# A change to a kernel

A Trainium2 kernel in raw Bass for eight cores. Each change is traced through the code before it is run; then its result is given, and at the end why.

## The inputs

From the reference program:

~~~python
D_MODEL = 1024
BATCH = 16
SEQ = 2048
DEPTH = 2
ATT_WIDTH = D_MODEL // 2
HEAD_DIM = 128
ATT_HEADS = ATT_WIDTH // HEAD_DIM
ROT_DIM = HEAD_DIM // 4
ROPE_THETA = 500000.0
MOBA_BLOCK = 256
MOBA_TOPK = 3
Q_CHUNK = 128
POOL_WIDTH = D_MODEL // 2
POOL_WINDOWS = (2, 4, 8, 16)
POOL_GROUPS = len(POOL_WINDOWS)
POOL_GROUP_W = POOL_WIDTH // POOL_GROUPS
EVEN_IN = 4 * ATT_WIDTH + 2 * POOL_WIDTH
S5_WIDTH = D_MODEL // 2
S5_GROUP_IN = 16
S5_GROUPS = S5_WIDTH // S5_GROUP_IN
S5_STATE = 64
CONV_WIDTH = D_MODEL // 2
CONV_K = 31
ODD_IN = 2 * S5_WIDTH + 3 * CONV_WIDTH
N_EVEN = (DEPTH + 1) // 2
N_ODD = DEPTH // 2
EPS = 1e-6
NEG = -1e30
def setup_inputs(seed: int = 0) -> dict:
    key = jax.random.key(seed)
    ks = jax.random.split(key, 24)
    nrm = jax.random.normal
    f32 = jnp.float32
    D = D_MODEL
    x = nrm(ks[0], (BATCH, SEQ, D), f32)
    pre_norm_g = 1.0 + 0.05 * nrm(ks[1], (DEPTH, D), f32)
    post_norm_g = 1.0 + 0.05 * nrm(ks[2], (DEPTH, D), f32)
    e_w_in = nrm(ks[3], (N_EVEN, D, EVEN_IN), f32) * D ** -0.5
    e_pool_w = nrm(ks[4], (N_EVEN, POOL_GROUPS, POOL_GROUP_W, POOL_GROUP_W), f32) * POOL_GROUP_W ** -0.5
    e_pool_scale = 1.0 + 0.05 * nrm(ks[5], (N_EVEN, POOL_WIDTH), f32)
    e_w_out = nrm(ks[6], (N_EVEN, ATT_WIDTH + POOL_WIDTH, D), f32) * (ATT_WIDTH + POOL_WIDTH) ** -0.5
    o_w_in = nrm(ks[7], (N_ODD, D, ODD_IN), f32) * D ** -0.5
    n_idx = jnp.arange(S5_STATE, dtype=f32)
    o_lam_re = -0.5 + 0.01 * nrm(ks[8], (N_ODD, S5_GROUPS, S5_STATE), f32)
    o_lam_im = math.pi * n_idx[None, None, :] + 0.01 * nrm(ks[9], (N_ODD, S5_GROUPS, S5_STATE), f32)
    o_log_dt = jax.random.uniform(ks[10], (N_ODD, S5_GROUPS), f32, math.log(1e-3), math.log(1e-1))
    o_b_re = nrm(ks[11], (N_ODD, S5_GROUPS, S5_STATE, S5_GROUP_IN), f32) * (2.0 * S5_GROUP_IN) ** -0.5
    o_b_im = nrm(ks[12], (N_ODD, S5_GROUPS, S5_STATE, S5_GROUP_IN), f32) * (2.0 * S5_GROUP_IN) ** -0.5
    o_c_re = nrm(ks[13], (N_ODD, S5_GROUPS, S5_GROUP_IN, S5_STATE), f32) * (2.0 * S5_STATE) ** -0.5
    o_c_im = nrm(ks[14], (N_ODD, S5_GROUPS, S5_GROUP_IN, S5_STATE), f32) * (2.0 * S5_STATE) ** -0.5
    o_d = nrm(ks[15], (N_ODD, S5_WIDTH), f32)
    o_glu_w = nrm(ks[16], (N_ODD, S5_WIDTH, 2 * S5_WIDTH), f32) * S5_WIDTH ** -0.5
    o_glu_b = 0.01 * nrm(ks[17], (N_ODD, 2 * S5_WIDTH), f32)
    o_dw = nrm(ks[18], (N_ODD, CONV_K, CONV_WIDTH), f32) * CONV_K ** -0.5
    o_ln_g = 1.0 + 0.05 * nrm(ks[19], (N_ODD, CONV_WIDTH), f32)
    o_ln_b = 0.01 * nrm(ks[20], (N_ODD, CONV_WIDTH), f32)
    o_pw = nrm(ks[21], (N_ODD, CONV_WIDTH, CONV_WIDTH), f32) * CONV_WIDTH ** -0.5
    o_w_out = nrm(ks[22], (N_ODD, S5_WIDTH + CONV_WIDTH, D), f32) * (S5_WIDTH + CONV_WIDTH) ** -0.5
    return {"x": x, "pre_norm_g": pre_norm_g, "post_norm_g": post_norm_g,
            "e_w_in": e_w_in, "e_pool_w": e_pool_w, "e_pool_scale": e_pool_scale, "e_w_out": e_w_out,
            "o_w_in": o_w_in, "o_lam_re": o_lam_re, "o_lam_im": o_lam_im, "o_log_dt": o_log_dt,
            "o_b_re": o_b_re, "o_b_im": o_b_im, "o_c_re": o_c_re, "o_c_im": o_c_im, "o_d": o_d,
            "o_glu_w": o_glu_w, "o_glu_b": o_glu_b, "o_dw": o_dw, "o_ln_g": o_ln_g, "o_ln_b": o_ln_b,
            "o_pw": o_pw, "o_w_out": o_w_out}
~~~

## The kernel

This version passes the check below. Parts that the changes do not touch are left out, as marked.

~~~python
import math
from contextlib import ExitStack
import numpy as np
import concourse.bass as bass
import concourse.mybir as mybir
from concourse.bass_utils import run_bass_kernel_spmd
F32 = mybir.dt.float32
BF16 = mybir.dt.bfloat16
I32 = mybir.dt.int32
ALU = mybir.AluOpType
AF = mybir.ActivationFunctionType
AX = mybir.AxisListType
# ... lines 13 to 80 left out
def build():
# ... lines 82 to 109 left out
    tab_d = dr("tab_scratch", [16, 128, 2, 256], "Internal")
    cw_d = dr("cw_scratch", [32, 128, 640], "Internal", BF16)
    cd = {k: dr("c_" + k, list(s)) for k, s in CONST_SHAPES.items()}
    with ExitStack() as top:
# ... lines 114 to 135 left out
        Y = sbt(top, "Y", [128, 4096], F32)
        R8t = sbt(top, "R8", [128, 9408], F32)
        R8 = R8t[:, :]
# ... lines 139 to 166 left out
        a_s, a_p, a_pv, a_ln, a_ri, a_ot, a_ga = [sem("a_" + k) for k in ("s", "p", "pv", "ln", "ri", "ot", "ga")]
        o_g, o_mm, o_sq, o_ad, o_rt, o_tm, o_x = [sem("o_" + k) for k in ("g", "mm", "sq", "ad", "rt", "tm", "x")]
        o_xr, o_st = [sem(f"o_xr{i}") for i in range(4)], [sem(f"o_st{i}") for i in range(4)]
        p_ld, p_ld1, p_sc, p_dve, p_pool, p_br, p_wc, p_K, p_wv, p_kmm, p_gtr, p_wr, p_cw, p_tabst, p_blst = [
# ... lines 171 to 204 left out
        def loadl1(e, name, b):
# ... lines 206 to 208 left out
            if name == "glu":
                dst, src = t[:, :, :].rearrange("p k n -> p (k n)").rearrange("p (k n) -> p k n", k=4), o_glu_w
            elif name == "pw":
                dst, src = t[:, 0:4, :], o_pw
            elif name in cols:
                dst, src = t[:], o_w_in[:, cols[name] * 512:(cols[name] + 1) * 512]
            else:
                hf = int(name[2])
                dst, src = t[:], o_w_out[:, hf * 512:(hf + 1) * 512]
            e.dma_start(out=dst, in_=src.rearrange("(k p) n -> p k n", p=128)).then_inc(w_ld[j % 3], 16)
        NP = 80
        def l1_stats(e, j, tt):
# ... lines 221 to 225 left out
            else:
                e.wait_ge(o_x, 16 + tt + 1)
            if tt >= 4:
                e.wait_ge(y_tr, o - 3)
            src = xn[tt % 4] if j else tm[tt % 4]
            e.activation(out=hn[tt % 4], in_=src, func=AF.Square, accum_out=nst[:, c0:c0 + 1]).then_inc(n_sq, 1)
# ... lines 232 to 235 left out
        def l1_scale(e, j, tt):
            e.wait_ge(y_rt, 16 * j + tt + 1)
            src = xn[tt % 4] if j else tm[tt % 4]
            e.scalar_tensor_tensor(out=hn[tt % 4], in0=src, scalar=nst[:, 4 * tt + 2:4 * tt + 3], in1=g1[:], op0=ALU.mult, op1=ALU.mult).then_inc(y_hb, 1)
# ... lines 240 to 294 left out
        def out_store(e, r, tt):
            e.wait_ge(o_x, 16 * r + tt + 1)
# ... lines 297 to 325 left out
        def out_add(e, r, tt):
            e.wait_ge(o_tm, 16 * r + tt + 1)
            e.wait_ge(o_xr[tt % 4], 16 * (4 * r + tt // 4 + 1))
            e.tensor_tensor(out=tm[tt % 4], in0=tm[tt % 4], in1=xr[tt % 4], op=ALU.add).then_inc(o_x, 1)
        def layer0(block):
            scale = 1.0 / math.sqrt(HD)
            items = [(qc, hp, kt) for qc in range(4) for hp in range(2) for kt in range(4 * qc + 4)]
            hf = hT[:, :, :].rearrange("p k t -> p (k t)").bitcast(F32)
            hbf = hb2[:, :].bitcast(F32)
            r8 = Region(R8)
            E, PT = r8.bf("E", 8, 128), [r8.bf(f"PT{i}", 2, 512) for i in range(3)]
            ropeC, Mrow = r8.f("ropeC", SEQ)[0:32, :], r8.bf("Mrow", SEQ)
            selall, stab = r8.f("selall", 8, 4, 32), r8.f("stab", 1024)
            onesm, poolw = r8.bf("onesm", 4, 128), r8.bf("poolw", 4, 128)
            gm, top8 = r8.f("gm", 4, 8, 8), r8.f("top8", 4, 8, 8)
            trineg, p32 = r8.bf("trineg", 128), r8.bf("p32", 128)
            kb32, kbar, kmx, pscale = r8.f("kb32", 4, 8), r8.bf("kbar", 4, 8), r8.f("kmx", 8), r8.f("pscale", 4)
            negmask, biasfix, rcnt = r8.f("negmask", 64), r8.f("biasfix", 64), r8.f("rcnt", 64)
            xs = [xb[:, 0, :], xb[:, 1, :]] + [Y[:, i * 1024:(i + 1) * 1024] for i in range(4)]
            r1 = [Y[0:32, 0:512], Y[0:32, 512:1024]]
            r2 = [Y[0:32, 1024:1536], Y[0:32, 1536:2048]]
            qn = Y[:, 0:2048]
            ub = [Y[:, 0:528], Y[:, 528:1056]]
            lev = [Y[:, 1056:1584], Y[:, 1584:2112]]
            mt = [Y[:, 2112:2368].bitcast(BF16), Y[:, 2368:2624].bitcast(BF16)]
            ev = [Y[:, 2624:3136], Y[:, 3136:3648]]
            sqt = [Y[:, 2624:3136].bitcast(BF16).rearrange("p (h t) -> p h t", h=2), Y[:, 3136:3648].bitcast(BF16).rearrange("p (h t) -> p h t", h=2)]
            ot, rinv = Y[:, 2048:3072].rearrange("p (u q) -> p u q", u=2), Y[:, 3072:3584]
            ropeS = xb[0:32, :, :].rearrange("p a n -> p (a n)")
            wrow = Y[:, 0:640].bitcast(BF16).rearrange("p (g n) -> p g n", g=32)
            cwt = [Y[:, 640 + i * 640:1280 + i * 640].bitcast(BF16).rearrange("p (g n) -> p g n", g=2) for i in range(2)]
            mI = Y[:, 1920:1936]
            su = Region(hf)
            PW, bb, bn = su.f("PW", 2, 16, 16), su.f("bb", 2, 16, 16), su.f("bn", 16, 16)
            crB, ciB, scn = su.f("crB", 16, 16), su.f("ciB", 16, 16), su.f("scn", 2, 256)
            over = su.off
            brep, G, CA = su.f("brep", 2, 4, 128), su.f("G", 2, 4, 128), su.f("CA", 2, 4, 16, 9)
            w1, w2 = su.f("w1", 1024), su.f("w2", 1024)
            Kall = su.bf("Kall", 8, 16, 8)
            su.off = over
            xj, ang, uu, rr = su.f("xj", 16, 16), su.f("ang", 2, 256), su.f("uu", 2, 256), su.f("rr", 2, 256)
            ui = su.f("ui", 2, 256).bitcast(I32)
            mg, h1, h2, brB, biB = [su.f(k, 16, 16) for k in ("mg", "h1", "h2", "brB", "biB")]
            sv = Region(hbf)
            toep = sv.bf("toep", 8, 16, 8)
            lrB, liB, dtB, jtab, dtv, x1, th, nr, den, fr, fi = [sv.f(k, 16) for k in ("lrB", "liB", "dtB", "jtab", "dtv", "x1", "th", "nr", "den", "fr", "fi")]
            q1, q2, mS = sv.f("q1", 2, 16), sv.f("q2", 2, 16), sv.f("mS", 8)
            blq = xb[:, :, :].rearrange("p a n -> p (a n)").bitcast(BF16).rearrange("p (a n) -> p a n", a=4)
            wv4 = blq[:, :, 0:512].rearrange("p a (g r m) -> p a g r m", g=2, r=2)
            wc4 = blq[:, :, 512:1024].rearrange("p a (g r m) -> p a g r m", g=2, r=2)
# ... lines 376 to 385 stand in the diff
            loads3 = ((crB, o_cre_B), (ciB, o_cim_B), (brB, o_bre_B), (biB, o_bim_B))
            W = ["v", "q", "k", "ga", "pu", "gb", "wo0", "wo1"]
            def wtile(name, b):
                return wr[(8 * b + W.index(name)) % 3]
            def w_ready(e, name, b):
                j = 8 * b + W.index(name)
                e.wait_ge(w_ld[j % 3], 16 * (j // 3 + 1))
            def norm_slot(call, tt):
                return tt % 6 if call == 0 else tt % 2
            def norm_used(call, tt):
                return tt // 6 + 1 if call == 0 else 3 + tt // 2 + 1
            @block.vector
            def _(e):
                def scale_rows(call, tt):
                    i, o = norm_slot(call, tt), 16 * call + tt
                    e.wait_ge(n_rt, o + 1)
                    e.scalar_tensor_tensor(out=hb[tt % 2], in0=xs[i], scalar=nst[:, 4 * tt + 2:4 * tt + 3], in1=gt[:], op0=ALU.mult, op1=ALU.mult).then_inc(n_hb, 1)
                def turn(call, tt):
                    e.wait_ge(n_tr, 16 * call + tt + 1)
                    e.tensor_copy(out=hT[:, :, tt * 128:(tt + 1) * 128], in_=psb[:, :].rearrange("p (k t) -> p k t", k=8)).then_inc(n_ht, 1)
                def rope(b):
                    def tail(q):
                        c, r = q % 4, q % 2
                        e.wait_ge(i_rot, 32 * b + q + 1)
                        if q >= 2:
                            e.wait_ge(i_rp, 32 * b + q - 1)
                        e.tensor_tensor(out=r2[r], in0=psf[2 + r][0:32, :], in1=ropeS[:, c * 512:(c + 1) * 512], op=ALU.mult).then_inc(i_r2, 1)
                    e.wait_ge(i_c, 80)
                    e.wait_ge(i_rs, 16 * (b + 1))
                    if b:
                        e.wait_ge(o_x, 16 * b)
                    for q in range(32):
                        c = q % 4
                        if q >= 1:
                            tail(q - 1)
                        e.wait_ge(i_qk, 32 * b + q + 1)
                        if q >= 2:
                            e.wait_ge(i_rp, 32 * b + q - 1)
                        e.tensor_tensor(out=r1[q % 2], in0=psf[4 + (16 + q) % 3][0:32, :], in1=ropeC[:, c * 512:(c + 1) * 512], op=ALU.mult).then_inc(i_dve, 1)
                    tail(31)
                def bounds(b):
                    e.wait_ge(i_rp, 32 * (b + 1))
                    if b:
                        e.wait_ge(a_gt, b)
                    for h in range(4):
                        e.tensor_reduce(out=kb32[:, h, :], in_=qkT[:, 4 + h, :].rearrange("p (n s) -> p n s", s=256), axis=AX.X, op=ALU.add).then_inc(a_kx, 1)
                        e.wait_ge(a_nm, 8 * b + h + 1)
# ... lines 433 to 441 left out
                def choose(b):
# ... lines 443 to 446 left out
                    e.tensor_tensor(out=gm, in0=psf[1][:, 0:256].rearrange("p (h i n) -> p h i n", h=4, i=8),
                                    in1=negmask[:, :].rearrange("p (i n) -> p i n", i=8).unsqueeze(1).broadcast_to([128, 4, 8, 8]), op=ALU.add).then_inc(a_sel, 1)
# ... lines 449 to 453 left out
                    e.tensor_tensor(out=gm, in0=gm, in1=top8[:, :, :, 2:3].broadcast_to([128, 4, 8, 8]), op=ALU.is_ge).then_inc(a_sel, 1)
# ... lines 455 to 457 left out
                    if b == 0:
                        e.wait_ge(p_pool, 1)
                    e.tensor_tensor(out=selall[:, :, :, 0:8].rearrange("p i h n -> p h i n"), in0=gm,
                                    in1=biasfix[:, :].rearrange("p (i n) -> p i n", i=8).unsqueeze(1).broadcast_to([128, 4, 8, 8]), op=ALU.add).then_inc(a_sel, 1)
                def rows(b):
                    e.wait_ge(a_selT, b + 1)
                    e.wait_ge(a_st, 2 * (b + 1))
                    for hf in range(2):
                        e.tensor_tensor(out=Mrow[:, 1024 + hf * 512:1536 + hf * 512], in0=psf[hf][:], in1=stab[:, hf * 512:(hf + 1) * 512], op=ALU.subtract).then_inc(a_mrd, 1)
                def pools(b):
                    ch = 44 * b
                    e.wait_ge(a_mr, b + 1)
                    for q in range(16):
# ... lines 471 to 479 left out
                        src = u
                        for lv in range(g + 1):
                            sh = 1 << lv
                            lo = 2 * sh
                            if lv:
                                e.wait_ge(i_ch, ch)
                            e.tensor_tensor(out=lev[lv % 2][:, lo:528], in0=src[:, lo:528], in1=src[:, lo - sh:528 - sh], op=ALU.add).then_inc(i_ch, 1)
                            ch += 1
                            src = lev[lv % 2]
# ... lines 489 to 492 left out
                        ins = e.scalar_tensor_tensor(out=mi, in0=src[:, 16:528], scalar=1.0 / w, in1=u[:, 16:528], op0=ALU.mult, op1=ALU.subtract)
                        if c == 0:
                            e.tensor_tensor(out=src[:, 0:16], in0=src[:, 16:32], in1=rcnt[:, g * 16:(g + 1) * 16], op=ALU.mult).then_inc(i_ch, 1)
                            ch += 1
                            e.wait_ge(i_ch, ch)
                            ins = e.tensor_tensor(out=mi[:, 0:16], in0=src[:, 0:16], in1=u[:, 16:32], op=ALU.subtract)
# ... lines 499 to 502 left out
                def tt_(o, x, y, op):
                    e.wait_ge(p_dve, n[0])
                    e.tensor_tensor(out=o, in0=x, in1=y, op=op).then_inc(p_dve, 1)
                    n[0] += 1
                def ts_(o, x, sc1, op0):
                    e.wait_ge(p_dve, n[0])
                    e.tensor_scalar(out=o, in0=x, scalar1=sc1, scalar2=None, op0=op0).then_inc(p_dve, 1)
                    n[0] += 1
                def cp_(o, x):
                    e.wait_ge(p_dve, n[0])
                    e.tensor_copy(out=o, in_=x).then_inc(p_dve, 1)
                    n[0] += 1
                def pj(t):
                    return t.unsqueeze(2).broadcast_to([128, 16, 16])
                s3 = scn[:, 0, :].rearrange("p (a j) -> p a j", a=16)
                c3 = scn[:, 1, :].rearrange("p (a j) -> p a j", a=16)
                def setup_angles():
                    e.wait_ge(p_ld, 16 * 9)
                    e.wait_ge(p_sc, 2)
                    tt_(x1, lrB, dtv, ALU.mult)
                    tt_(th, liB, dtv, ALU.mult)
                    jb = jtab.unsqueeze(1).broadcast_to([128, 16, 16])
                    tt_(xj, pj(x1), jb, ALU.mult)
                    at["xj"] = n[0]
                    tt_(ang[:, 0, :].rearrange("p (a j) -> p a j", a=16), pj(th), jb, ALU.mult)
                    ts_(ang[:, 1, :], ang[:, 0, :], math.pi / 2, ALU.add)
                    ts_(uu, ang, 1.0 / (2 * math.pi), ALU.mult)
                    cp_(ui, uu)
                    cp_(uu, ui)
                    e.wait_ge(p_dve, n[0])
                    e.scalar_tensor_tensor(out=rr, in0=uu, scalar=-2 * math.pi, in1=ang, op0=ALU.mult, op1=ALU.add).then_inc(p_dve, 1)
                    n[0] += 1
                    at["rr"] = n[0]
                    tt_(q1[:, 0, :], lrB, lrB, ALU.mult)
                    tt_(q1[:, 1, :], liB, liB, ALU.mult)
                    tt_(den, q1[:, 0, :], q1[:, 1, :], ALU.add)
                    e.wait_ge(p_dve, n[0])
                    e.reciprocal(out=den, in_=den).then_inc(p_dve, 1)
                    n[0] += 1
                def setup_input():
                    e.wait_ge(p_sc, 4)
                    e.wait_ge(p_ld1, 64)
                    tt_(PW[:, 0, :, :], mg, c3, ALU.mult)
                    tt_(PW[:, 1, :, :], mg, s3, ALU.mult)
                    cp_(rho[:], mg[:, :, 15])
                    ar, ai = PW[:, 0, :, 6], PW[:, 1, :, 6]
                    ts_(nr, ar, -1.0, ALU.add)
                    tt_(q1[:, 0, :], nr, lrB, ALU.mult)
                    tt_(q1[:, 1, :], ai, liB, ALU.mult)
                    tt_(q2[:, 0, :], ai, lrB, ALU.mult)
                    tt_(q2[:, 1, :], nr, liB, ALU.mult)
                    tt_(fr, q1[:, 0, :], q1[:, 1, :], ALU.add)
                    tt_(fr, fr, den, ALU.mult)
                    tt_(fi, q2[:, 0, :], q2[:, 1, :], ALU.subtract)
                    tt_(fi, fi, den, ALU.mult)
                    tt_(h1, brB, pj(fr), ALU.mult)
                    tt_(h2, biB, pj(fi), ALU.mult)
                    tt_(bb[:, 0, :, :], h1, h2, ALU.subtract)
                    tt_(h1, biB, pj(fr), ALU.mult)
                    tt_(h2, brB, pj(fi), ALU.mult)
                    tt_(bb[:, 1, :, :], h1, h2, ALU.add)
                    ts_(bn, bb[:, 1, :, :], -1.0, ALU.mult)
                    at["bb"] = n[0]
                def prod(dst_r, dst_i, xr_, xi, q, j0, nj):
                    A_ = slice(4 * q, 4 * q + 4)
                    w1_, w2_ = [w[:, 0:64 * nj].rearrange("p (a i j) -> p a i j", a=4, i=16) for w in (w1, w2)]
                    pr = PW[:, 0, A_, j0:j0 + nj].unsqueeze(2).broadcast_to([128, 4, 16, nj])
                    pi_ = PW[:, 1, A_, j0:j0 + nj].unsqueeze(2).broadcast_to([128, 4, 16, nj])
                    br = xr_[:, A_, :].unsqueeze(3).broadcast_to([128, 4, 16, nj])
                    bi = xi[:, A_, :].unsqueeze(3).broadcast_to([128, 4, 16, nj])
                    tt_(w1_, br, pr, ALU.mult)
                    tt_(w2_, bi, pi_, ALU.mult)
                    tt_(dst_r, w1_, w2_, ALU.subtract)
                    tt_(w1_, br, pi_, ALU.mult)
                    tt_(w2_, bi, pr, ALU.mult)
                    tt_(dst_i, w1_, w2_, ALU.add)
                def setup_ca(q):
                    if q:
                        e.wait_ge(p_kmm, 2 * q)
                        e.wait_ge(p_wc, 4 * q)
                    prod(CA[:, 0], CA[:, 1], crB, ciB, q, 7, 9)
                    at["ca", q] = n[0]
                def setup_g(q):
                    if q:
                        e.wait_ge(p_gtr, 2 * q)
# ... lines 588 to 622 stand in the diff
                        e.wait_ge(p_blst, 32 * q)
                    ts_(toep, Kall, mS[:, 0:1], ALU.mult)
                    for s in range(1, 8):
                        e.wait_ge(p_dve, n[0])
                        e.scalar_tensor_tensor(out=toep[:, :, :, s:8], in0=Kall[:, :, :, 0:8 - s], scalar=mS[:, s:s + 1], in1=toep[:, :, :, s:8],
                                               op0=ALU.mult, op1=ALU.add).then_inc(p_dve, 1)
                        n[0] += 1
                    at["T", q] = n[0]
                def setup_dve():
                    setup_angles()
                    setup_input()
                    for q in range(4):
                        setup_ca(q)
# ... lines 636 to 642 stand in the diff
                        qc, hp, kt = items[n]
                        pi = 2 * qc + hp
                        if n % 5 == 2:
                            scale_rows(1, n // 5)
                        if kt == 4 * qc + 3:
                            e.wait_ge(a_pv, n + 1)
                            e.wait_ge(*((a_ga, 2 * pi) if pi else (i_gp, 16)))
                            for u in range(2):
                                e.tensor_tensor(out=ot[:, u, :], in0=psf[4 + u][:], in1=gaT[:, 2 * hp + u, qc * 512:(qc + 1) * 512], op=ALU.mult).then_inc(a_ot, 1)
                        if n % 5 == 4:
                            turn(1, n // 5)
                def output(b):
                    if b == 0:
                        e.wait_ge(o_g, 16)
                    else:
                        e.wait_ge(y_g, 16)
                        e.wait_ge(p_tabst, 64)
                    e.wait_ge(a_ga, 16 * (b + 1))
                    for tt in range(16):
                        out_scale(e, b, tt)
                        if b == 1:
                            if tt >= 3:
                                l1_ht(e, 0, tt - 3)
                            if tt >= 1:
                                l1_scale(e, 0, tt - 1)
                    if b == 1:
                        l1_ht(e, 0, 13)
                        l1_scale(e, 0, 15)
                        l1_ht(e, 0, 14)
                        l1_ht(e, 0, 15)
                e.wait_ge(s_const, 16)
                e.tensor_copy(out=identb[:], in_=identf[:]).then_inc(s_const, 1)
                e.wait_ge(n_g, 16)
                for tt in range(16):
                    scale_rows(0, tt)
                    if tt:
                        turn(0, tt - 1)
                turn(0, 15)
                for b in range(NB):
                    rope(b)
                    bounds(b)
                    choose(b)
                    pools(b)
                    if b == 0:
                        attend()
                    else:
                        setup_dve()
                    output(b)
            @block.sync
            def _(e):
                e.dma_start(out=identf[:], in_=cd["ident"][:, :]).then_inc(s_const, 16)
                e.dma_start(out=gt[:], in_=pre_g[0:1, :].partition_broadcast(128)).then_inc(n_g, 16)
                def xload(call, tt):
                    i = norm_slot(call, tt)
                    e.dma_start(out=xs[i], in_=x_d[call, tt * 128:(tt + 1) * 128, :]).then_inc(nx_ld[i], 16)
                def rope_s():
                    e.dma_start(out=ropeS, in_=cd["ropeS"][:, :]).then_inc(i_rs, 16)
                for tt in range(16):
                    if tt == 2:
                        w_ready(e, "v", 0)
                    elif tt >= 6:
                        e.wait_ge(n_hb, tt - 5)
                    xload(0, tt)
                    if tt == 5:
                        e.dma_start(out=ropeC, in_=cd["ropeC"][:, :]).then_inc(i_c, 16)
                        e.dma_start(out=pscale, in_=e_pool_scale[:, :]).then_inc(i_c, 16)
                        e.dma_start(out=rcnt, in_=cd["rcnt"][:, :]).then_inc(i_c, 16)
                        e.dma_start(out=negmask, in_=cd["negmask"][:, :]).then_inc(i_c, 16)
                        e.dma_start(out=biasfix, in_=cd["biasfix"][:, :]).then_inc(i_c, 16)
                e.wait_ge(n_hb, 16)
                rope_s()
                e.wait_ge(i_r2, 32)
                def cwstore(n):
                    e.wait_ge(p_cw, 2 * n + 2)
                    e.dma_start(out=cw_d[2 * n:2 * n + 2].rearrange("g p n -> p g n"), in_=cwt[n % 2]).then_inc(p_cwst[n % 2], 16)
                for tt in range(16):
                    if tt >= 2:
                        e.wait_ge(n_hb, 16 + tt - 1)
                    xload(1, tt)
                    if tt >= 3:
                        cwstore(tt - 3)
                for n in range(13, 16):
                    cwstore(n)
                e.wait_ge(n_hb, 32)
                rope_s()
                e.dma_start(out=gt[:], in_=post_g[0:1, :].partition_broadcast(128)).then_inc(o_g, 16)
                e.wait_ge(i_gb, 16)
                for i in range(2):
                    e.wait_ge(p_cwst[i], 16 * 8)
                e.wait_ge(a_pv, NP)
                e.wait_ge(n_tr, 32)
                for dst, src in loads:
                    e.dma_start(out=dst, in_=src[:, :]).then_inc(p_ld, 16)
                residuals(e, 0)
                for dst, src in ((dS, o_dS), (glub, o_glub), (lng, o_lng), (lnb, o_lnb)):
                    e.dma_start(out=dst[:], in_=src[:, :]).then_inc(p_ld, 16)
                e.wait_ge(i_mm, 192)
                for dst, src in loads3:
                    e.dma_start(out=dst, in_=src[:, :, :]).then_inc(p_ld1, 16)
# ... lines 742 to 755 stand in the diff
                residuals(e, 1)
            @block.gpsimd
            def _(e):
                cols = {"v": 2, "q": 0, "k": 1, "ga": 3, "pu": 4, "gb": 5}
                def loadw(name, b):
                    j = order.index((0, name, b))
                    if name in cols:
                        src = e_w_in[:, cols[name] * 512:(cols[name] + 1) * 512]
                    else:
                        hf = int(name[2])
                        src = e_w_out[:, hf * 512:(hf + 1) * 512]
                    e.dma_start(out=wr[j % 3][:], in_=src.rearrange("(k p) n -> p k n", p=128)).then_inc(w_ld[j % 3], 16)
                loadw("v", 0)
                e.wait_ge(n_hb, 8)
                loadw("q", 0)
                e.dma_start(out=onesb[:], in_=cd["ones"][:, :]).then_inc(a_cp, 16)
                e.dma_start(out=p32, in_=cd["p32"][:, :]).then_inc(i_cp, 16)
                e.wait_ge(n_hb, 13)
                loadw("k", 0)
                e.memset(selall, 0.0).then_inc(p_pool, 1)
                e.dma_start(out=onesm, in_=cd["onesm"][:, :, :]).then_inc(a_cp, 16)
                e.dma_start(out=poolw, in_=e_pool_w.rearrange("g c d -> c g d")).then_inc(a_cp, 16)
                e.dma_start(out=trineg, in_=cd["trineg"][:, :]).then_inc(a_cp, 16)
                e.dma_start(out=E, in_=cd["esel"][:, :, :]).then_inc(a_cp, 16)
                for b in range(NB):
                    mm = 96 * b
                    for q in range(32):
                        j, c, r = q // 4, q % 4, q % 2
                        e.wait_ge(i_r2, 32 * b + q + 1)
                        e.tensor_tensor(out=qkT[0:32, j, c * 512:(c + 1) * 512], in0=r1[r], in1=r2[r], op=ALU.add).then_inc(i_rp, 1)
                        if q == 0:
                            e.wait_ge(i_mm, mm + 16)
                            loadw("ga", b)
                        elif q == 16:
                            e.wait_ge(i_mm, mm + 32)
                            loadw("pu", b)
                    e.wait_ge(i_mm, mm + 48)
                    loadw("gb", b)
                    e.wait_ge(i_mm, mm + 64)
                    loadw("wo0", b)
                    for q in range(16):
                        g, c = pool_at[q]
                        if q == 15:
                            e.wait_ge(i_mm, mm + 96)
                            loadw("wo1", b)
                        e.wait_ge(i_gb, 16 * b + q + 1)
                        x = gbT[:, g, c * 512:(c + 1) * 512]
                        e.tensor_tensor(out=x, in0=ev[q % 2], in1=x, op=ALU.mult).then_inc(i_gp, 1)
                    if b + 1 < NB:
                        loadw("v", b + 1)
                    if b == 0:
                        e.wait_ge(i_gb, 16)
                        e.dma_start(out=wrow, in_=o_wrow[:, :, :]).then_inc(p_wr, 16)
                        e.dma_start(out=mI, in_=cd["maskI"][:, :]).then_inc(p_wr, 16)
                    else:
                        loadl1(e, "su", 0)
# ... lines 812 to 817 stand in the diff
                        g = [gaT[:, 2 * hp + u, qc * 512:(qc + 1) * 512] for u in range(2)]
# ... lines 819 to 831 stand in the diff
                            for _ in range((2, 4, 4, 8, 8, 6, 0, 0)[pi]):
                                n = cg // 2
                                if n >= 2:
                                    e.wait_ge(p_cwst[n % 2], 16 * (n // 2))
                                e.tensor_tensor(out=cwt[n % 2][:, cg % 2, :].rearrange("p (d i r) -> p d i r", d=5, i=16),
                                                in0=wrow[:, cg, :].rearrange("p (d r) -> p d r", d=5).unsqueeze(2).broadcast_to([128, 5, 16, 8]),
                                                in1=mI.unsqueeze(1).unsqueeze(3).broadcast_to([128, 5, 16, 8]), op=ALU.mult).then_inc(p_cw, 1)
                                cg += 1
                    for tt in range(16):
                        out_add(e, b, tt)
                    if b + 1 < NB:
                        e.wait_ge(o_mm, 16 * (b + 1))
                        loadw("q", b + 1)
                        loadw("k", b + 1)
            @block.tensor
            def _(e):
                def tr(call, tt):
                    e.wait_ge(n_hb, 16 * call + tt + 1)
                    if call + tt == 0:
                        e.wait_ge(s_const, 17)
                    if call or tt:
                        e.wait_ge(n_ht, 16 * call + tt)
                    for k in range(8):
                        ins = e.transpose(out=psb[:, k * 128:(k + 1) * 128], in_=hb[tt % 2][:, k * 128:(k + 1) * 128], identity=identb[:])
                    ins.then_inc(n_tr, 1)
                def group(b, n, name, q):
                    p = n - 3
                    if p < 0:
                        if b:
                            e.wait_ge(o_tm, 16 * b - 1)
                    elif p < 16:
                        e.wait_ge(i_act, 64 * b + p + 1)
                    elif p < 48:
                        e.wait_ge(i_dve, 32 * b + p - 15)
                    else:
                        e.wait_ge(i_act, 64 * b + 16 + p - 47)
                    w, m, c = wtile(name, b), q // 4, q % 4
                    for k in range(8):
                        if name == "v":
                            ins = e.matmul(psf[4 + n % 3][:], lhsT=hT[:, k, q * 128:(q + 1) * 128], rhs=w[:, k, :], start=(k == 0), stop=(k == 7))
                        else:
                            ins = e.matmul(psf[4 + n % 3][:], lhsT=w[:, k, m * 128:(m + 1) * 128], rhs=hT[:, k, c * 512:(c + 1) * 512],
                                           start=(k == 0), stop=(k == 7))
                    ins.then_inc(i_mm, 1)
                def rot(b, q):
                    j, c = q // 4, q % 4
                    e.wait_ge(i_qk, 32 * b + q + 1)
                    if q >= 2:
# ... lines 880 to 959 left out
                def setup_pe(n):
# ... lines 961 to 963 left out
                    if st < 2:
                        gi = st
                        if gi == 0:
                            e.wait_ge(p_dve, at["ca", q])
# ... lines 968 to 980 left out
                    else:
                        h2_ = st - 2
                        if h2_ == 0:
                            e.wait_ge(p_dve, at["G", q])
# ... lines 985 to 991 left out
                def attend(b):
# ... lines 993 to 1012 left out
                    def values(n):
                        qc, hp, kt = items[n]
                        pi = 2 * qc + hp
# ... lines 1016 to 1018 left out
                        if first and pi:
                            e.wait_ge(a_ln, 8 * b + pi)
# ... lines 1021 to 1023 left out
                        for u in range(2):
                            if first and pi:
                                e.wait_ge(a_ot, 16 * b + 2 * (pi - 1) + u + 1)
# ... lines 1027 to 1076 left out
            def _(e):
# ... lines 1078 to 1091 left out
                def project(b):
# ... lines 1093 to 1123 left out
                    e.activation(out=stab, in_=qn[:, 1024:2048], func=AF.Sqrt).then_inc(a_st, 1)
# ... lines 1125 to 1143 left out
                def setup_act(n):
# ... lines 1145 to 1148 left out
                    elif n == 4:
                        e.wait_ge(p_dve, at["xj"])
                        e.activation(out=mg, in_=xj, func=AF.Exp).then_inc(p_sc, 1)
                    elif n == 8:
                        e.wait_ge(p_dve, at["rr"])
# ... lines 1154 to 1157 left out
                    if st == 0:
                        e.wait_ge(p_dve, at["bb"])
                        if q:
                            e.wait_ge(p_kmm, 2 * q)
                        for ri, src in ((0, bb[:, 0, 4 * q:4 * q + 4, :]), (1, bn[:, 4 * q:4 * q + 4, :])):
                            e.activation(out=brep[:, ri].rearrange("p a (i s) -> p a i s", s=8),
                                         in_=src.unsqueeze(3).broadcast_to([128, 4, 16, 8]), func=AF.Copy).then_inc(p_br, 1)
                    elif st == 1:
                        e.wait_ge(p_dve, at["ca", q])
                        e.wait_ge(p_pool, 3)
# ... lines 1168 to 1174 left out
                    elif st < 4:
                        gi = st - 2
                        e.wait_ge(p_kmm, 2 * q + gi + 1)
                        if q:
                            e.wait_ge(p_dve, at["T", q - 1])
# ... lines 1180 to 1187 left out
                def attend(b):
                    oi = NP * b
                    def sums(pi):
                        e.wait_ge(a_pv, oi + [n for n in range(NP) if 2 * items[n][0] + items[n][1] == pi][-1] + 1)
                        e.wait_ge(*((a_ga, 16 * b + 2 * pi) if pi else (i_gp, 16 * (b + 1))))
                        e.activation(out=rinv, in_=psf[6][:], func=AF.Ln).then_inc(a_ln, 1)
                        if b:
                            for u in range(2):
                                e.activation(out=ot[:, u, :], in_=psf[4 + u][:], func=AF.Copy).then_inc(a_ot, 1)
                    def inverse(pi):
                        e.wait_ge(a_ln, 8 * b + pi + 1)
                        e.activation(out=rinv, in_=rinv, func=AF.Exp, scale=-1.0).then_inc(a_ri, 1)
                    if b:
                        e.wait_ge(o_x, 16 * b)
                    for n in range(NP):
                        qc, hp, kt = items[n]
                        pi = 2 * qc + hp
# ... lines 1205 to 1210 left out
                        if pi and kt == 0:
                            sums(pi - 1)
                        elif pi and kt == 1:
                            inverse(pi - 1)
# ... lines 1215 to 1235 left out
        def layer1(block):
# ... lines 1237 to 1239 left out
            r8 = Region(R8)
            tab = [r8.f("tab", 2, 256) for i in range(4)]
# ... lines 1242 to 1259 left out
            u1 = [gu[:, i * 1024:(i + 1) * 1024].bitcast(F32) for i in range(4)] + [t.rearrange("p r k -> p (r k)") for t in tab]
# ... lines 1261 to 1266 left out
            def gluw(b, lo, hi):
                return w1tile("glu", b)[:, :, :].rearrange("p k n -> p (k n)").rearrange("p (k n) -> p k n", k=4)[:, :, lo:hi]
# ... lines 1269 to 1277 left out
            def _(e):
# ... lines 1279 to 1286 left out
                def tbload(b, p):
# ... lines 1288 to 1292 left out
                    e.dma_start(out=tab[p % 4], in_=tab_d[p]).then_inc(tb_ld[p % 4], 16)
# ... lines 1294 to 1372 left out
            def _(e):
                def back(b, p):
                    i, o = p % 2, 32 * b + 2 * p
                    tc = tab[p % 4][:, 0:1, :].broadcast_to([128, 2, 256])
                    ts_ = tab[p % 4][:, 1:2, :].broadcast_to([128, 2, 256])
# ... lines 1378 to 1385 left out
                    e.tensor_tensor(out=X[i][:, 0, 1:257], in0=Q1[:, 0, :], in1=Q2[:, 1, :], op=ALU.subtract).then_inc(s_x, 1)
                    e.tensor_tensor(out=X[i][:, 1, 1:257], in0=Q1[:, 1, :], in1=Q2[:, 0, :], op=ALU.add).then_inc(s_x, 1)
                e.wait_ge(o_mm, 32)
                load_halves(e, 0)
                for b in range(NB):
# ... lines 1391 to 1410 left out
                    def center(n):
# ... lines 1412 to 1418 left out
                        e.tensor_tensor(out=u1[n % NU], in0=c16[:, ct, c * 512:(c + 1) * 512], in1=mean[:, c, :], op=ALU.subtract).then_inc(c_lv, 1)
# ... lines 1420 to 1643 left out
            def _(e):
# ... lines 1645 to 1649 left out
                def scan(b, p):
                    i, o = p % 2, 32 * b + 2 * p
                    v = psf[i][:, :].rearrange("p (r k) -> p r k", r=2)
                    tc = tab[p % 4][:, 0:1, :].broadcast_to([128, 2, 256])
                    ts_ = tab[p % 4][:, 1:2, :].broadcast_to([128, 2, 256])
# ... lines 1655 to 1661 left out
                    e.tensor_tensor(out=R[i][:, 0, :], in0=P1[:, 0, :], in1=P2[:, 1, :], op=ALU.add).then_inc(s_r, 1)
                    e.tensor_tensor(out=R[i][:, 1, :], in0=P1[:, 1, :], in1=P2[:, 0, :], op=ALU.subtract).then_inc(s_r, 1)
                    for ri in range(2):
                        e.wait_ge(s_r, o + ri + 1)
                        e.tensor_tensor_scan(out=R[i][:, ri, :], data0=rho[:, p:p + 1].broadcast_to([128, 256]), data1=R[i][:, ri, :],
                                             initial=0.0, op0=ALU.mult, op1=ALU.add).then_inc(s_z, 1)
                def skip(b, p):
                    e.wait_ge(s_y, 16 * b + p + 1)
                    for gi in range(2):
                        g = 2 * p + gi
                        e.scalar_tensor_tensor(out=U[:, g, :], in0=U[:, g, :], scalar=dS[:, g:g + 1], in1=psf[2 + p % 2][:, gi * 256:(gi + 1) * 256],
                                               op0=ALU.mult, op1=ALU.add).then_inc(s_d, 1)
                def variance(b, c):
# ... lines 1675 to 1678 left out
                    e.tensor_tensor(out=m2[:, c, :], in0=psf[(4, 2)[c % 2]][:], in1=m2[:, c, :], op=ALU.subtract).then_inc(c_dv, 1)
# ... lines 1680 to 1684 left out
                for b in range(NB):
# ... lines 1686 to 1698 left out
                    for n in range(16):
# ... lines 1700 to 1703 left out
                        e.scalar_tensor_tensor(out=tgf[n % 2], in0=psf[n % 2][:], scalar=glub[:, mt:mt + 1], in1=sgf[n % 2],
                                               op0=ALU.add, op1=ALU.mult).then_inc(s_tg, 1)
# ... lines 1706 to 1786 left out
~~~

## The check

Each version is built for the chip and then run in the instruction-level simulator with its race detector on. The run must end, and the outputs must be finite and agree with the reference within bounds. A version can fail by a data race, a semaphore race, a deadlock, NaN or inf, wrong values, a read of memory that it has not written, or a refusal by the build. The simulator fills memory that was never written with NaN and refuses most reads of bytes that still belong to an earlier tile.

## Change 1, to the kernel above

~~~diff
--- before.py
+++ after.py
@@ -376,10 +376,11 @@
             base = Y[:, 3584:4096].rearrange("p (a r k) -> p a r k", a=16, r=2)
             tabq = Y[:, 0:2048].rearrange("p (a r k) -> p a r k", a=4, r=2)
             psbF = psb[:, :].bitcast(F32)
+            pw1, pw2 = R8[:, 3072:4096], stab
             pool_at = [(3 - q % 4, q // 4) for q in range(16)]
             halo = Y[:, 3648:3712].rearrange("p (g t) -> p g t", g=4)
             at = {}
-            s0 = (20, 40, 55, 70)
+            s0 = (20, 36, 50, 65)
             at_pe = {s0[q] + 3 * st: (q, st) for q in range(4) for st in range(4)}
             at_act = {min(s0[q] + (-1, 0, 2, 5, 8, 11)[st], NP - 1): (q, st) for q in range(4) for st in range(6)}
             loads = ((lrB, o_lamre_B), (liB, o_lamim_B), (dtB, o_dt_B), (jtab, cd["jtab"]), (mS, cd["maskS"]))
@@ -588,35 +589,19 @@
                     prod(G[:, 0].rearrange("p a (i s) -> p a i s", s=8), G[:, 1].rearrange("p a (i s) -> p a i s", s=8),
                          bb[:, 0, :, :], bb[:, 1, :, :], q, 0, 8)
                     at["G", q] = n[0]
-                def double(t, lo, w, np_):
-                    k0, t_ = t
-                    A4 = w1[:, 0:np_ * 2 * w].rearrange("p (a r k) -> p a r k", a=np_, r=2)
-                    B4 = w2[:, 0:np_ * 2 * w].rearrange("p (a r k) -> p a r k", a=np_, r=2)
-                    src = t_[:, :, :, 1 - k0:w + 1 - k0]
-                    ec = t_[:, :, 0:1, lo - k0:lo + 1 - k0].broadcast_to([128, np_, 2, w])
-                    es_ = t_[:, :, 1:2, lo - k0:lo + 1 - k0].broadcast_to([128, np_, 2, w])
-                    tt_(A4, src, ec, ALU.mult)
-                    tt_(B4, src, es_, ALU.mult)
-                    tt_(t_[:, :, 0, lo + 1 - k0:lo + 1 + w - k0], A4[:, :, 0, :], B4[:, :, 1, :], ALU.subtract)
-                    tt_(t_[:, :, 1, lo + 1 - k0:lo + 1 + w - k0], A4[:, :, 1, :], B4[:, :, 0, :], ALU.add)
                 def setup_turns():
                     cp_(base[:, :, 0, 0], c3[:, :, 15])
                     cp_(base[:, :, 1, 0], s3[:, :, 15])
                     for m in range(4):
-                        double((1, base), 1 << m, 1 << m, 16)
-                def setup_rotations(q):
-                    if q:
-                        e.wait_ge(p_tabst, 16 * q)
-                    else:
-                        e.wait_ge(o_x, 16)
-                    e.wait_ge(p_dve, n[0])
-                    e.memset(tabq[:, :, 0, 0:1], 1.0).then_inc(p_dve, 1)
-                    e.memset(tabq[:, :, 1, 0:1], 0.0).then_inc(p_dve, 1)
-                    n[0] += 2
-                    cp_(tabq[:, :, :, 1:17], base[:, 4 * q:4 * q + 4])
-                    for m in range(4, 8):
-                        double((0, tabq), 1 << m, min(1 << m, 255 - (1 << m)), 4)
-                    at["tab", q] = n[0]
+                        w = 1 << m
+                        A4, B4 = [t[:, 0:32 * w].rearrange("p (a r k) -> p a r k", a=16, r=2) for t in (w1, w2)]
+                        ec = base[:, :, 0:1, w - 1:w].broadcast_to([128, 16, 2, w])
+                        es_ = base[:, :, 1:2, w - 1:w].broadcast_to([128, 16, 2, w])
+                        tt_(A4, base[:, :, :, 0:w], ec, ALU.mult)
+                        tt_(B4, base[:, :, :, 0:w], es_, ALU.mult)
+                        tt_(base[:, :, 0, w:2 * w], A4[:, :, 0, :], B4[:, :, 1, :], ALU.subtract)
+                        tt_(base[:, :, 1, w:2 * w], A4[:, :, 1, :], B4[:, :, 0, :], ALU.add)
+                    at["base"] = n[0]
                 def setup_toeplitz(q):
                     e.wait_ge(p_K, 2 * q + 2)
                     if q:
@@ -636,7 +621,6 @@
                         setup_g(q)
                         if q == 0:
                             setup_turns()
-                        setup_rotations(q)
                         setup_toeplitz(q)
                 def attend():
                     for n in range(NP):
@@ -742,14 +726,14 @@
                 e.wait_ge(i_r2, 64)
                 e.dma_start(out=g1[:], in_=pre_g[1:2, :].partition_broadcast(128)).then_inc(y_g, 16)
                 for q in range(4):
-                    e.wait_ge(p_dve, at["tab", q])
-                    e.dma_start(out=tab_d[4 * q:4 * q + 4].rearrange("a p r k -> p a r k"), in_=tabq).then_inc(p_tabst, 16)
                     e.wait_ge(p_dve, at["T", q])
                     e.dma_start(out=blob_d[4 * q:4 * q + 4, :, 1024:1280].rearrange("a p (g n) -> p a g n", g=2),
                                 in_=toep[:, :, :, :].rearrange("p (a g) i r -> p a g (i r)", g=2)).then_inc(p_blst, 16)
                     e.wait_ge(p_wc, 4 * q + 4)
                     e.wait_ge(p_wv, 4 * q + 4)
                     e.dma_start(out=blob_d[4 * q:4 * q + 4, :, 0:1024].rearrange("a p n -> p a n"), in_=blq).then_inc(p_blst, 16)
+                    e.wait_ge(p_pool, 3 + 2 * (4 + q) + 19 * (q + 1))
+                    e.dma_start(out=tab_d[4 * q:4 * q + 4].rearrange("a p r k -> p a r k"), in_=tabq).then_inc(p_tabst, 16)
                 e.wait_ge(i_gb, 32)
                 e.wait_ge(p_tabst, 64)
                 e.wait_ge(a_pv, 2 * NP)
@@ -812,6 +796,27 @@
                         e.wait_ge(i_r2, 64)
                         e.memset(wv4, 0.0).then_inc(p_pool, 1)
                         e.memset(wc4, 0.0).then_inc(p_pool, 1)
+                    made = [3]
+                    def own(ins):
+                        ins.then_inc(p_pool, 1)
+                        made[0] += 1
+                    def rotations(q):
+                        e.wait_ge(*((p_tabst, 16 * q) if q else (p_dve, at["base"])))
+                        if q == 0:
+                            e.wait_ge(o_x, 16)
+                        own(e.memset(tabq[:, :, 0, 0:1], 1.0))
+                        own(e.memset(tabq[:, :, 1, 0:1], 0.0))
+                        own(e.tensor_copy(out=tabq[:, :, :, 1:17], in_=base[:, 4 * q:4 * q + 4]))
+                        for m in range(4, 8):
+                            lo = 1 << m
+                            w = min(lo, 255 - lo)
+                            A4, B4 = [t[:, 0:8 * w].rearrange("p (a r k) -> p a r k", a=4, r=2) for t in (pw1, pw2)]
+                            e.wait_ge(p_pool, made[0])
+                            own(e.tensor_tensor(out=A4, in0=tabq[:, :, :, 1:w + 1], in1=tabq[:, :, 0:1, lo:lo + 1].broadcast_to([128, 4, 2, w]), op=ALU.mult))
+                            own(e.tensor_tensor(out=B4, in0=tabq[:, :, :, 1:w + 1], in1=tabq[:, :, 1:2, lo:lo + 1].broadcast_to([128, 4, 2, w]), op=ALU.mult))
+                            e.wait_ge(p_pool, made[0])
+                            own(e.tensor_tensor(out=tabq[:, :, 0, lo + 1:lo + 1 + w], in0=A4[:, :, 0, :], in1=B4[:, :, 1, :], op=ALU.subtract))
+                            own(e.tensor_tensor(out=tabq[:, :, 1, lo + 1:lo + 1 + w], in0=A4[:, :, 1, :], in1=B4[:, :, 0, :], op=ALU.add))
                     cg = 0
                     for pi in range(8):
                         qc, hp = pi // 2, pi % 2
@@ -819,13 +824,15 @@
                         if b:
                             for u in range(2):
                                 e.wait_ge(a_ot, 16 + 2 * pi + u + 1)
-                                e.tensor_tensor(out=ot[:, u, :], in0=ot[:, u, :], in1=g[u], op=ALU.mult).then_inc(p_pool, 1)
+                                own(e.tensor_tensor(out=ot[:, u, :], in0=ot[:, u, :], in1=g[u], op=ALU.mult))
                         e.wait_ge(a_ri, 8 * b + pi + 1)
                         for u in range(2):
                             e.wait_ge(a_ot, 16 * b + 2 * pi + u + 1)
                             if b:
-                                e.wait_ge(p_pool, 3 + 2 * pi + u + 1)
+                                e.wait_ge(p_pool, made[0] - 1 + u)
                             e.tensor_tensor(out=g[u], in0=ot[:, u, :], in1=rinv, op=ALU.mult).then_inc(a_ga, 1)
+                        if b and 3 <= pi <= 6:
+                            rotations(pi - 3)
                         if b == 0:
                             if pi == 0:
                                 e.wait_ge(p_wr, 32)
~~~

### Trace

1. The diff in order.
 - Names: `pw1 = R8[:, 3072:4096]`, `pw2 = stab`; `s0` goes from (20,40,55,70) to (20,36,50,65), moving the `at_pe`/`at_act` keys.
 - Vector: `double` and `setup_rotations` go; `setup_turns` gets the doubling inline and sets `at["base"]`. The call in `setup_dve` goes.
 - Sync: the `tabq` store moves behind the two blob stores of each `q`, gated on `p_pool` instead of `at["tab", q]`.
 - Pool: `made`, `own` and `rotations(q)` write `tabq`, `pw1`, `pw2`. The `ot` multiplies count through `own`, and `rotations(pi - 3)` runs for b=1, pi=3..6.

2. Where do `pw1` and `pw2` lie? By the printed shapes, in fp32 columns of R8: E 0..512, three PT to 2048, `ropeC` 2048..4096, Mrow to 5120, `selall` to 6144, `stab` to 7168. Thus `pw1` is the upper half of `ropeC`. `Region` itself is left out. The largest product is `8 * w` = 8*127 = 1016 columns, within 1024.

3. Is `ropeC` or `stab` still live when Pool writes? `ropeC` is loaded once and last read by `rope(1)` on Vector; `stab` is last read by `rows(1)`, whose call site is left out, though it must precede `setup_dve`. `rotations(0)` waits `(p_dve, at["base"])`, an increment Vector makes in `setup_dve` after `rope(1)` and `pools(1)`. The Trainium skill states that the VectorE queue is strict FIFO and that the next op starts only when the pipe is empty, so those reads are over. The ScalarE write of `stab` precedes `rows` through `a_st`. Attention's PT and Mrow lie outside both ranges.

4. Who else holds `tabq` = Y[0:2048] in b=1? `r1`/`r2` are read by Pool's own rope adds; `ub`/`lev` are consumed by Vector in `pools(1)`; `qn` feeds `stab`, before `rows`. The `cwt` stores out of Y[640:1920] are DMA reads: sync waits `p_cwst` at 128 for each parity before issuing `loads`, and Vector's `setup_angles` waits `p_ld` at 144. The base wait therefore carries that order to Pool. The removed Vector wait `o_x` 16 is still in `rope(1)`, and it now also stands in `rotations(0)`. `ot` (2048..3072) and `rinv` (3072..3584) are disjoint from `tabq` and `base`.

5. Does `base` hold the same numbers? Old: source index 0..w, factor at lo-1 = w-1, target w..2w. New: identical, for w = 1,2,4,8, giving 16 entries; the work area is 32*8 = 256 of 1024. For `tabq`: columns 0 set, 1..16 copied, then lo=16 writes 17..32, lo=32 writes 33..64, lo=64 writes 65..128, lo=128 with w=127 writes 129..255. All 256 columns are written before the store, and each factor at `lo` was written by the previous trip.

6. Are Pool's own hazards closed? Each trip waits `made[0]` before A4/B4 and again before the subtract and add. That covers `tabq` RAW and the reuse of `pw1`/`pw2` on the next trip. The next `q` overwrites after `p_tabst` 16q. All operands span 128 partitions from partition 0, so each Q7 core rereads only what it wrote.

7. Count `p_pool`. The `selall` memset gives 1; the two zeroing memsets in b=1 give 3, matching `made = [3]`. In b=0 no `own` is executed. b=1: pi=0,1,2 give 5,7,9; pi=3 gives 11; `rotations(0)` adds 3+4*4 = 19, giving 30. Sync asks 3+2*4+19 = 30. Then pi=4: 32, 51; sync 3+10+38 = 51. pi=5: 53, 72; sync 72. pi=6: 74, 93; sync 93. pi=7 ends at 95. The product wait `made[0] - 1 + u` at pi=4 is 31 then 32, exactly the two `ot` multiplies. One engine increments this semaphore, so no foreign increment fills a wait. The visible waits elsewhere, 1 and 3, still name the memsets.

8. Does Pool blocked on `p_tabst` lock with ScalarE? The items per pi are 4,4,8,8,12,12,16,16, so pi starts are 0,4,8,16,24,36,48,64. `sums(4)` at n=36 asks `a_ga` 16+8 = 24, which is pi=3's products, issued before `rotations(0)`. `sums(5)` at n=48 asks 26, before `rotations(1)`; `sums(7)` asks 30, before `rotations(3)`. ScalarE never waits on a rotation by these lines.

9. And the other direction? `rotations(1)` starts after `inverse(4)` at n=37 and needs the q=0 store, behind `T(0)`, `p_wc` 4, `p_wv` 4. The q=0 ScalarE steps are 19,20,22,25,28,31. `rotations(2)`, after n=49, needs q=1 steps 35,36,38,41,44,47. `rotations(3)`, after n=65, needs q=2 steps 49,50,52,55,58,61. Each set ends before Pool's start. With the old `s0[1]` = 40 the last step would be n=51, after 49; that is the visible purpose of the new table.

10. Does sync's new order starve `p_blst`? `setup_toeplitz(1)` needs 32: both q=0 blob stores precede the `p_pool` 30 wait. `setup_toeplitz(2)` needs 64, behind `p_pool` 30, which Pool can reach after n=25. `setup_toeplitz(3)` needs 96, behind 51, reachable after n=37. ScalarE at n=67 waits `T(2)`; nothing in that chain waits for n=67.

11. Do step keys collide? PE: 20,23,26,29,36,39,42,45,50,53,56,59,65,68,71,74. ScalarE: the lists above and 64,65,67,70,73,76. All are distinct and below 80, and none equals 4 or 8. PE step 36 needs `p_br` from ScalarE 35; ScalarE 38 needs PE 36. Parts of `setup_pe` and both `attend` bodies are left out, so their interleaving inside one n is not visible.

12. Does anything reuse `base` or the work areas too early? Vector's `output(1)` waits `p_tabst` 64 and `a_ga` 32; the pi=7 products follow `rotations(3)` in Pool's stream on every core. Sync's `residuals(e, 1)` follows `p_tabst` 64. `at["base"]` is filled in the vector function, printed before Pool's.

13. Are the operands legal? Pool touches SBUF only. `tensor_tensor` patterns are partition plus three free dims with zero-step broadcasts, as in the `cwt` multiply, whose free dims are 5,16,8. `tensor_copy` has dims 4,2,16.

14. Weighing: no fault was found. The riskiest new access is Pool's write of `tabq` and `pw2` while Vector still works on setup; `e.wait_ge(*((p_tabst, 16 * q) if q else (p_dve, at["base"])))` closes it. The residual doubt is the left-out interleaving at n=36. The forecast is that the version passes.

Verdict before the run: it passes the check (chance of passing: 83 in 100).

### Result

The version passed the check. It also gave the right result on a Trainium2 chip.

## Why change 1 passed

A near version deadlocked:

~~~text
DeadlockException: Deadlock detected!
simulate(): machine quiescent with 5 timeline(s) still parked — deadlock:
  Core 0: ACT waits for SP, SP waits for ACT.
  Core 0: ACT is stuck at I-9602 (EventSemaphore, just before kernel.py:1180): p_blst (Sem185) is 80 and must be >= 96. SP I-1774 (DMACopy, kernel.py:734) would add 16, but comes 1 instruction after I-1773, where SP is stuck; 2 more instructions would add to it.
  Core 0: SP is stuck at I-1773 (EventSemaphore, just before kernel.py:734): p_wv (Sem179) is 10 and must be >= 12. ACT I-9645 (Activation, kernel.py:1193) would add 1, but comes 43 instructions after I-9602, where ACT is stuck; 3 more instructions would add to it.
[cut]
~~~

From that version to this one (the hunks that bear on the fault; 3 others are left out):

~~~diff
--- before.py
+++ after.py
@@ -381,5 +381,5 @@
             halo = Y[:, 3648:3712].rearrange("p (g t) -> p g t", g=4)
             at = {}
-            s0 = (20, 35, 48, 60)
+            s0 = (20, 36, 50, 65)
             at_pe = {s0[q] + 3 * st: (q, st) for q in range(4) for st in range(4)}
             at_act = {min(s0[q] + (-1, 0, 2, 5, 8, 11)[st], NP - 1): (q, st) for q in range(4) for st in range(6)}
~~~

The easiest place to break was `s0 = (20, 36, 50, 65)`, because `at_act` is a dict keyed by item number and a repeated key silently drops the earlier step. Here the ScalarE keys are 19, 20, 22, 25, 28, 31; 35, 36, 38, 41, 44, 47; 49, 50, 52, 55, 58, 61; 64, 65, 67, 70, 73, 76. All 24 differ.

In the near version `s0 = (20, 35, 48, 60)` gives 48 + 11 = 59 for step (2, 5) and 60 - 1 = 59 for step (3, 0). The later entry wins, so step (2, 5) is never issued. The message fits: `p_wv` is 10, short of 12 for q=2, and the only adders left are I-9645 and 3 more. Those four are likely steps (3, 4) and (3, 5) at two each.

SP therefore holds the second blob store of q=2, so `p_blst` stays at 80 (64 plus the toep store). ACT waits for 96 at I-9602, likely step (3, 1) at item 60; its line is left out. The rule comes from the code: Python dict keys.

The three left-out hunks are not shown; the printed part of the message names only `p_blst` and `p_wv`, and the repeated key accounts for both.

The trace in hindsight. The forecast was right. Step 11 decided it: it listed the keys and found them distinct.

Step 8 is false: "ScalarE never waits on a rotation". `sums(5)` needs `a_ga` 26, the pi=4 products, which Pool issues after `rotations(0)`; `sums(6)` at item 64 needs 28, after `rotations(1)`; `sums(7)` needs 30, after `rotations(2)`. These need stores only up to q=1, whose last ScalarE step is item 47, so these waits form no cycle.

Step 3 is false in "the next op starts only when the pipe is empty": the Trainium skill's VectorE page says an op that is not held starts earlier.

Two slips change nothing. Step 5 says each factor at `lo` came from the previous trip, but at lo=16 it came from the copy. Step 13 gives every `tensor_tensor` three free dims, but the subtract and add into `tabq` have two.

Step 9's "visible purpose" is a guess; step 3's `rows` call site and step 11's attend interleaving rested on left-out lines. The simulator pass and the chip run leave both unhit.

To carry over. When a change moves start offsets that feed a dict comprehension of scheduled steps, list every generated key and check for repeats, since a repeated key drops a step and its semaphore increments without any error.
